# A change to a kernel

A Trainium2 kernel in raw Bass. Each change is traced through the code before it is run; then its result is given, and at the end why.

## The inputs

From the reference program:

~~~python
D_MODEL = 1024
BATCH = 1
SEQ = 512
DEPTH = 2
N_A_LAYERS = DEPTH // 2
N_B_LAYERS = DEPTH - N_A_LAYERS
EPS = 1e-5
N_MOD = 9
D_FF = 2816
FFN_HALF = 0.5
SSM_EXPAND = 2
D_INNER = SSM_EXPAND * D_MODEL
SSM_HEADDIM = 64
SSM_HEADS = D_INNER // SSM_HEADDIM
SSM_GROUPS = 8
SSM_STATE = 128
CONV_WIDTH = 4
CHUNK = 128
CONV_DIM = D_INNER + 2 * SSM_GROUPS * SSM_STATE
IN_PROJ_DIM = D_INNER + CONV_DIM + SSM_HEADS
ATT_HEADS = 16
KV_HEADS = 4
HEAD_DIM = 64
WINDOW = 128
kernel_name = "yoco_mamba2_swa_sink_macaron_adaln"
_drawn_inputs = setup_inputs
def setup_inputs(seed: int = 0) -> dict:
    key = jax.random.key(seed)
    ks = jax.random.split(key, 32)
    f32 = jnp.float32
    nrm = lambda k, shape, s: jax.random.normal(k, shape, f32) * s
    D = D_MODEL
    dt0 = jnp.exp(jax.random.uniform(ks[10], (N_A_LAYERS, SSM_HEADS), f32,
                                     np.log(1e-3), np.log(1e-1)))
    dt_bias = dt0 + jnp.log(-jnp.expm1(-dt0))
    return {
        "x": nrm(ks[0], (BATCH, SEQ, D), 1.0),
        "c": nrm(ks[1], (BATCH, D), 1.0),
        "ffn_norm_w": 1.0 + nrm(ks[2], (DEPTH, 2, D), 0.02),
        "ffn_w_gu": nrm(ks[3], (DEPTH, 2, D, 2 * D_FF), D ** -0.5),
        "ffn_w_down": nrm(ks[4], (DEPTH, 2, D_FF, D), D_FF ** -0.5),
        "mod_w": nrm(ks[5], (DEPTH, D, N_MOD * D), 0.5 * D ** -0.5),
        "mod_b": nrm(ks[6], (DEPTH, N_MOD * D), 0.02),
        "mix_norm_w": 1.0 + nrm(ks[7], (DEPTH, D), 0.02),
        "ssm_w_in": nrm(ks[8], (N_A_LAYERS, D, IN_PROJ_DIM), D ** -0.5),
        "ssm_conv_w": nrm(ks[9], (N_A_LAYERS, CONV_WIDTH, CONV_DIM), CONV_WIDTH ** -0.5),
        "ssm_conv_b": nrm(ks[11], (N_A_LAYERS, CONV_DIM), 0.02),
        "ssm_dt_bias": dt_bias,
        "ssm_a_log": jnp.log(jax.random.uniform(ks[12], (N_A_LAYERS, SSM_HEADS), f32, 1.0, 16.0)),
        "ssm_d": 1.0 + nrm(ks[13], (N_A_LAYERS, SSM_HEADS), 0.1),
        "ssm_norm_w": 1.0 + nrm(ks[14], (N_A_LAYERS, D_INNER), 0.02),
        "ssm_w_out": nrm(ks[15], (N_A_LAYERS, D_INNER, D), D_INNER ** -0.5),
        "kv_norm_w": 1.0 + nrm(ks[16], (D,), 0.02),
        "kv_mod_w": nrm(ks[17], (D, 2 * D), 0.5 * D ** -0.5),
        "kv_mod_b": nrm(ks[18], (2 * D,), 0.02),
        "w_kv": nrm(ks[19], (D, 2 * KV_HEADS * HEAD_DIM), D ** -0.5),
        "b_kv": nrm(ks[20], (2 * KV_HEADS * HEAD_DIM,), 0.02),
        "attn_w_q": nrm(ks[21], (N_B_LAYERS, D, ATT_HEADS * HEAD_DIM), D ** -0.5),
        "attn_b_q": nrm(ks[22], (N_B_LAYERS, ATT_HEADS * HEAD_DIM), 0.02),
        "attn_sinks": nrm(ks[23], (N_B_LAYERS, ATT_HEADS), 0.5),
        "attn_w_o": nrm(ks[24], (N_B_LAYERS, ATT_HEADS * HEAD_DIM, D), (ATT_HEADS * HEAD_DIM) ** -0.5),
        "attn_b_o": nrm(ks[25], (N_B_LAYERS, D), 0.02),
        "final_norm_w": 1.0 + nrm(ks[26], (D,), 0.02),
    }
def setup_inputs(seed=0):
    import zlib
    import numpy as np
    out = dict(_drawn_inputs(seed))
    spreads = {}
    factors = {'ffn_norm_w': 8.0,
     'mix_norm_w': 6.58,
     'ssm_conv_b': 21.217,
     'ssm_d': 200.0,
     'ssm_norm_w': 26.613,
     'kv_norm_w': 21.356,
     'kv_mod_b': 8.0,
     'b_kv': 64.0,
     'attn_b_q': 8.0,
     'attn_sinks': 200.0,
     'attn_b_o': 64.0,
     'final_norm_w': 23.397}
    for name, (base, spread) in spreads.items():
        noise = np.random.default_rng([zlib.crc32(name.encode()), seed]).standard_normal(out[name].shape)
        drawn = base * np.exp(spread * noise) if base else spread * noise
        out[name] = __import__('jax').numpy.asarray(drawn.astype(out[name].dtype))
    for name, factor in factors.items():
        out[name] = (out[name] * factor).astype(out[name].dtype)
    return out
~~~

## The kernel

This version passes the check below. Parts that the changes do not touch are left out, as marked.

~~~python
from contextlib import ExitStack
import concourse.bass as bass
from concourse import mybir
F32 = mybir.dt.float32
F32R = mybir.dt.float32r
ALU = mybir.AluOpType
ACT = mybir.ActivationFunctionType
AX = mybir.AxisListType
P = 128
D = 1024
T = 512
DT = D // P
# ... lines 13 to 15 left out
HEADS, GROUPS, HPG, HDIM = 32, 8, 4, 64
NCH = T // P
# ... lines 18 to 20 left out
RING = 4
ONE = 1
SLAB = 8 * P
GU_SLABS = 2 * FT
DOWN_SPJ = 3
FFN_SLABS = GU_SLABS + DOWN_SPJ * DT
IN_SLABS = 6 * GROUPS
OUT_SLABS = 2 * DT
# ... lines 29 to 32 left out
S_IN = S_FFN0 + FFN_SLABS
S_OUT = S_IN + IN_SLABS
S_FFN1 = S_OUT + OUT_SLABS
S_KV = S_FFN1 + FFN_SLABS
# ... lines 37 to 43 left out
NMOD = 20
# ... lines 45 to 56 left out
SSM_CONV = GROUPS * 4 * 5
# ... lines 58 to 61 left out
def trunk(nc, w_stream, w_mod, w_dt, x_in, c_in, cols_in, ssm_cols_in, ssm_rows_in, att_rows_in, out):
    ctx = ExitStack()
    with ctx:
        def sem(name):
            return ctx.enter_context(nc.semaphore(name))
        def sb(stack, name, shape, dt=F32):
            return stack.enter_context(nc.sbuf_tensor(name, shape, dt))
        ones = sb(ctx, "ones", [P, P])
# ... lines 70 to 72 left out
        mod = sb(ctx, "mod", [P, NMOD, DT])
# ... lines 74 to 78 left out
        h_hi = sb(ctx, "h_hi", [P, DT, T], F32R)
        h_lo = sb(ctx, "h_lo", [P, DT, T], F32R)
# ... lines 81 to 83 left out
        tmp = sb(ctx, "tmp", [P, 2, T])
        sumsq = sb(ctx, "sumsq", [P, T])
# ... lines 86 to 97 left out
        with ExitStack() as s:
            y_hi = sb(s, "y_hi", [P, 16, T], F32R)
            y_lo = sb(s, "y_lo", [P, 16, T], F32R)
            xs = sb(s, "xs", [P, 2, 2, T])
            bc = sb(s, "bc", [P, 2, 2, T])
            zs = sb(s, "zs", [P, 2, T])
            with ExitStack() as r:
                wdt = sb(r, "wdt", [P, DT, HEADS])
                wdt_hi = sb(r, "wdt_hi", [P, DT, HEADS], F32R)
                wdt_lo = sb(r, "wdt_lo", [P, DT, HEADS], F32R)
# ... lines 108 to 133 stand in the diff
            with ExitStack() as r:
                sb(r, "gap", [P, 2 * D])
                hkv_hi = sb(r, "hkv_hi", [P, DT, T], F32R)
                hkv_lo = sb(r, "hkv_lo", [P, DT, T], F32R)
            q_all = sb(s, "q_all", [P, DT, T])
            q_cur = sb(s, "q_cur", [P, 2, T])
            o_hi = sb(s, "o_hi", [P, DT, T], F32R)
# ... lines 141 to 150 left out
        bank = [ctx.enter_context(nc.psum_tensor(f"bank{i}", [P, T], F32)) for i in range(8)]
        raw_loaded = [sem(f"raw_loaded{i}") for i in range(RING)]
        w_hi, w_lo, slab_used = sem("w_hi"), sem("w_lo"), sem("slab_used")
        in_loaded, c_loaded, x_loaded = sem("in_loaded"), sem("c_loaded"), sem("x_loaded")
        ssm_loaded, att_loaded = sem("ssm_loaded"), sem("att_loaded")
        consts, c_ready = sem("consts"), sem("c_ready")
        mod_loaded = [sem("mod_loaded0"), sem("mod_loaded1")]
        first_loaded = [sem(f"first_loaded{i}") for i in range(8 * MOD_FIRST)]
        first_sq_ready = sem("first_sq_ready")
        mod_step, mod_col = sem("mod_step"), sem("mod_col")
        col_step = sem("col_step")
        half_done = sem("half_done")
        ss_step, sq_ready, x_ready, stat_done, rs_step = (
            sem("ss_step"), sem("sq_ready"), sem("x_ready"), sem("stat_done"), sem("rs_step"))
        t_ready, h_hi_ready, h_lo_ready = sem("t_ready"), sem("h_hi_ready"), sem("h_lo_ready")
        silu_done, a_ready, a_hi_ready, a_lo_ready = (
            sem("silu_done"), sem("a_ready"), sem("a_hi_ready"), sem("a_lo_ready"))
        out_ready, out_stored = sem("out_ready"), sem("out_stored")
# ... lines 169 to 172 left out
        def prep_hi(act, b4, l, width=SLAB):
            s = l % RING
            act.wait_ge(raw_loaded[s], 16 * (b4 + l // RING) + 16)
            act.wait_ge(slab_used, 4 * b4 + l + 1)
            nc.scalar.activation(w_hi_sb[:, s, 0:width], raw[:, s, 0:width], ACT.Copy).then_inc(w_hi, 1)
        def prep_lo(dve, b4, l, width=SLAB):
            s = l % RING
            dve.wait_ge(w_hi, 4 * b4 + l + 1)
            nc.vector.tensor_tensor(w_lo_sb[:, s, 0:width], raw[:, s, 0:width], w_hi_sb[:, s, 0:width],
                                    ALU.subtract).then_inc(w_lo, 1)
# ... lines 183 to 186 left out
        def use_slab(pe, b4, l, ps, m_hi, m_lo, k0=0, tiles=8, ktiles=8, ready=None):
            s = l % RING
            pe.wait_ge(w_lo, 4 * b4 + l + 1)
            for k in range(tiles):
                if ready is not None:
                    ready(k0 + k)
                w = slice(k * P, (k + 1) * P)
                mm = product3(ps, w_hi_sb[:, s, w], w_lo_sb[:, s, w], m_hi[:, k0 + k, :], m_lo[:, k0 + k, :],
                              k0 + k == 0, k0 + k == ktiles - 1)
            mm.then_inc(slab_used, 1)
        half = (slice(0, T // 2), slice(T // 2, T))
        h_before = (0, 8, 24, 40, 56, 64, 80)
        def x_before(st):
            return 9 * (st - 1)
        def rs_before(st):
            return 4 * st - 2 if st else 0
        def use_pair_half(pe, b4, l, banks, m_hi, m_lo, hf, ready=None):
            for k in range(8):
# ... lines 205 to 207 left out
                for q in range(2):
# ... lines 209 to 211 left out
                    mm = product3(banks[q][:, half[hf]], w_hi_sb[:, s, w], w_lo_sb[:, s, w],
# ... lines 213 to 215 left out
        def use_pair(pe, b4, l, banks, m_hi, m_lo, ready=None):
# ... lines 217 to 357 left out
        def project_scalar(act, n0, spj, st, last=False):
# ... lines 359 to 374 left out
        def project_vector(dve, n0, spj, gate, st, last=False, mod0=None):
# ... lines 376 to 441 left out
        def ffn_scalar(act, k, n0, st, mod0=None, halved=False, last=False):
            def turn(i, v, part, first=False):
                b4 = n0 // 4 + i
# ... lines 445 to 466 left out
        def ffn_vector(dve, k, n0, g, st, mod0, cols_before, halved=False, last=False):
            def turn(i, v, part, first=False):
                b4 = n0 // 4 + i
# ... lines 470 to 478 left out
                def leave(u):
                    f = 2 * i + u
                    dve.wait_ge(silu_done, FT * k + f + 1)
                    dve.wait_ge(slab_used, RING + 4 * b4 + 2 * u + 2)
                    dve.wait_ge(a_lo_ready, ONE + FT * k + f)
                    nc.vector.tensor_tensor(tmp[:, 1, :], tmp[:, 0, :], bank[2 * u + 1][:, :],
                                            ALU.mult).then_inc(a_ready, 1)
                    dve.wait_ge(a_hi_ready, FT * k + f + 1)
                    nc.vector.tensor_tensor(a_lo[:, f, :], tmp[:, 1, :], a_hi[:, f, :],
                                            ALU.subtract).then_inc(a_lo_ready, 1)
# ... lines 489 to 499 left out
                if part == 1:
                    mod_collect(dve, v)
            ffn_turns(dve, mod0, turn, halved)
            dve.wait_ge(mod_col, g + 1)
            nc.vector.tensor_scalar(gate_col[:, :], mod[:, g, :], 0.5, None, ALU.mult).then_inc(col_step, 1)
            dve.wait_ge(col_step, cols_before + 1)
            project_vector(dve, n0 + GU_SLABS, DOWN_SPJ, lambda j: gate_col[:, j:j + 1], st, last, down_mod(mod0))
        wdt_split, dtp_done, soft_act, soft_dve, dec_done = (
            sem("wdt_split"), sem("dtp_done"), sem("soft_act"), sem("soft_dve"), sem("dec_done"))
# ... lines 509 to 553 stand in the diff
            ready = lambda j: pe.wait_ge(h_lo_ready, h_before[1] + j + 1)
            use_pair_half(pe, n4, 0, bank[0:2], h_hi, h_lo, 0, ready)
            stat_tensor(pe, 1, 1)
            use_pair_half(pe, n4, 2, bank[2:4], h_hi, h_lo, 0)
            use_pair_half(pe, n4, 0, bank[0:2], h_hi, h_lo, 1, ready)
            pe.wait_ge(wdt_split, 2)
            for k in range(DT):
                mm = product3(bank[4][0:HEADS, :], wdt_hi[:, k, :], wdt_lo[:, k, :], h_hi[:, k, :], h_lo[:, k, :],
                              k == 0, k == DT - 1)
            mm.then_inc(dtp_done, 1)
            pe.wait_ge(soft_act, 1)
            pe.wait_ge(ssm_consts, 6)
            for c in range(NCH):
                mm = nc.tensor.transpose(bank[5][:, c * HEADS:(c + 1) * HEADS], rstd[0:HEADS, chunk[c]],
# ... lines 568 to 620 stand in the diff
            return v[:, g, t, tap:tap + 1]
        def conv_tile(pp, t):
            return xs[:, pp, t, :] if t < 2 else bc[:, pp, t - 2, :]
        def conv_scalar(act, g, pp, t, used, ps):
            act.wait_ge(slab_used, used)
            nc.scalar.activation(conv_tile(pp, t), ps, ACT.Identity, bias=conv_cols(g, t, 4),
                                 scale=conv_cols(g, t, 3)).then_inc(conv_init, 1)
        def conv_vector(dve, g, pp, t, ps):
            y = conv_tile(pp, t)
            dve.wait_ge(conv_init, 4 * g + t + 1)
            for back in range(1, 4):
                if back > 1:
                    dve.wait_ge(conv_step, 3 * (4 * g + t) + back - 1)
                nc.vector.scalar_tensor_tensor(y[:, back:], ps[:, 0:T - back], conv_cols(g, t, 3 - back),
                                               y[:, back:], ALU.mult, ALU.add).then_inc(conv_step, 1)
        def silu_tiles(act, g, pp, tiles):
# ... lines 637 to 642 stand in the diff
            nc.scalar.activation(wdt_hi[:, :, :], wdt[:, :, :], ACT.Copy).then_inc(wdt_split, 1)
            conv_scalar(act, 0, 0, 0, RING + S_IN + 1, bank[0][:, :])
            conv_scalar(act, 0, 0, 1, RING + S_IN + 2, bank[1][:, :])
            prep_hi(act, n4, 4)
            prep_hi(act, n4, 5)
            act.wait_ge(dtp_done, 1)
            nc.scalar.activation(rstd[0:HEADS, :], bank[4][0:HEADS, :], ACT.Copy).then_inc(soft_act, 1)
            act.wait_ge(soft_dve, 2)
            nc.scalar.activation(soft[:, 2, :], soft[:, 1, :], ACT.Exp).then_inc(soft_act, 1)
# ... lines 652 to 683 stand in the diff
                        z_copy(s - 1)
# ... lines 685 to 701 stand in the diff
                nc.scalar.activation(rstd[:, :], bank[7][:, :], ACT.Ln, bias=eps[:, 0:1],
                                     scale=1.0 / (2 * P)).then_inc(grs_step, 1)
                act.wait_ge(grs_step, 2 * g + 1)
                nc.scalar.activation(rstd[:, :], rstd[:, :], ACT.Exp, scale=-0.5).then_inc(grs_step, 1)
# ... lines 706 to 722 stand in the diff
                    square_half(act, 2, 0)
        def ssm_vector(dve):
            n4 = S_IN // 4
            dve.wait_ge(ssm_loaded, 48)
            step = [0]
            def link(ins):
                step[0] += 1
                ins.then_inc(soft_dve, 1)
                dve.wait_ge(soft_dve, step[0])
            dve.wait_ge(wdt_split, 1)
            nc.vector.tensor_tensor(wdt_lo[:, :, :], wdt[:, :, :], wdt_hi[:, :, :], ALU.subtract).then_inc(wdt_split, 1)
# ... lines 734 to 739 left out
            bias = ssm_rows[:, 0:HEADS].unsqueeze(1).broadcast_to([P, NCH, HEADS])
# ... lines 741 to 747 left out
            link(nc.vector.tensor_tensor(sv, e, na, ALU.mult))
            link(nc.vector.tensor_tensor(s2, sv, sv, ALU.mult))
            link(nc.vector.tensor_scalar(na, s2, 1.0 / 17, None, ALU.mult))
            for odd in (15, 13, 11, 9, 7, 5, 3):
                link(nc.vector.scalar_tensor_tensor(na, na, 1.0 / odd, s2, ALU.add, ALU.mult))
            link(nc.vector.scalar_tensor_tensor(na, na, 1.0, sv, ALU.add, ALU.mult))
            link(nc.vector.tensor_scalar(v, v, 0.0, None, ALU.max))
            link(nc.vector.scalar_tensor_tensor(dtv, na, 2.0, v, ALU.mult, ALU.add))
            dve.wait_ge(soft_act, 3)
            ea = ssm_rows[:, HEADS:2 * HEADS].unsqueeze(1).broadcast_to([P, NCH, HEADS])
# ... lines 758 to 872 stand in the diff
                    update_half(dve, bank[1], mod[:, M_GMA, j:j + 1], 0)
        k_ready, v_ready = sem("k_ready"), sem("v_ready")
        def kv_tensor(pe):
            n4 = S_KV // 4
            ready = lambda j: pe.wait_ge(h_lo_ready, h_before[3] + j + 1)
            for hf in range(2):
                use_pair_half(pe, n4, 0, bank[0:2], hkv_hi, hkv_lo, hf, ready)
                if hf == 0:
                    stat_tensor(pe, 3, 1)
                    pe.wait_ge(w_lo, 4 * n4 + 4)
                for c in range(2 * hf, 2 * hf + 2):
                    o = slice((c - 2 * hf) * 2 * P, (c - 2 * hf + 1) * 2 * P)
                    for k in range(DT):
                        w = slice(k * P, (k + 1) * P)
                        mm = product3(bank[2 + hf][:, o], hkv_hi[:, k, chunk[c]], hkv_lo[:, k, chunk[c]],
                                      w_hi_sb[:, 2:4, w], w_lo_sb[:, 2:4, w], k == 0, k == DT - 1)
            mm.then_inc(slab_used, 2)
        def kv_scalar(act):
            n4 = S_KV // 4
            norm_scalar(act, 4, M_SH1B, h_hi)
            for l in range(2):
                act.wait_ge(slab_used, RING + S_KV + l + 1)
                b = COLS["b_k"][0] + l
                nc.scalar.activation(k_all[:, l, :], bank[l][:, :], ACT.Identity, bias=cols[:, b:b + 1]).then_inc(k_ready, 1)
            prep_hi(act, n4, 4)
            prep_hi(act, n4, 5)
        def kv_vector(dve):
            n4 = S_KV // 4
# ... lines 901 to 905 left out
            dve.wait_ge(slab_used, RING + S_KV + 4)
            for l in range(2):
                nc.vector.tensor_tensor(v_all[:, 2 * l:2 * l + 2, :], bank[2 + l][:, :].rearrange("p (c d) -> p c d", c=2),
                                        att_rows[:, 0:KV * HDIM].unsqueeze(1).broadcast_to([P, 2, KV * HDIM]),
                                        ALU.add).then_inc(v_ready, 1)
        att_consts, bq_ready, q_ready, gb_step = sem("att_consts"), sem("bq_ready"), sem("q_ready"), sem("gb_step")
        pad_ready, q_cur_ready, scored = sem("pad_ready"), sem("q_cur_ready"), sem("scored")
# ... lines 913 to 916 left out
        def att_tensor(pe):
            ready = lambda j: pe.wait_ge(h_lo_ready, h_before[5] + j + 1)
# ... lines 919 to 927 left out
            def scores(kt, n):
# ... lines 929 to 935 left out
                for ab in range(2):
                    for b in range(2):
                        q0 = (2 * half + b) * P
                        mm = nc.tensor.matmul(bank[2 * half + ab][:, b * 2 * P:(b + 1) * 2 * P],
# ... lines 940 to 942 left out
            def turn(kt, n):
                half = n % 2
                pe.wait_ge(normed, 8 * kt + n + 1)
                for ab in range(2):
                    for b in range(2):
                        for part in range(2):
                            if half == 0 and b == 0 and part == 0:
                                continue
                            mm = nc.tensor.transpose(bank[4 + ab][:, (2 * b + part) * P:(2 * b + part + 1) * P],
# ... lines 952 to 1231 left out
        def _(dve):
# ... lines 1233 to 1264 left out
            for hf in range(2):
                dve.wait_ge(rs_step, rs_before(6) + 2 * hf + 2)
                for j in range(DT):
                    nc.vector.scalar_tensor_tensor(x[:, j, half[hf]], x[:, j, half[hf]], cols[:, w + j:w + j + 1],
                                                   rstd[:, half[hf]], ALU.mult, ALU.mult).then_inc(out_ready, 1)
                    if hf == 0 and j == 3:
                        dve.wait_ge(slab_used, RING + SLABS)
                        update_half(dve, bank[7], gate, 1)
        @block.tensor
        def _(pe):
            pe.wait_ge(slab_used, RING)
            for j in range(DT):
                pe.wait_ge(first_sq_ready, j + 1)
                mm = nc.tensor.matmul(bank[6][:, :], ones[:, :], first_sq[:, j, :], start=(j == 0), stop=(j == DT - 1))
            mm.then_inc(stat_done, 1)
# ... lines 1280 to 1287 left out
def lay_out(i):
# ... lines 1289 to 1304 left out
    z, xbc = tiles(w_in[:, :DIN]), tiles(w_in[:, DIN:DIN + DIN + 2 * GROUPS * P])
    def group_order(t, g):
        return [t[2 * g], t[2 * g + 1], t[16 + g], t[24 + g]]
    order = group_order(xbc, 0)
    for g in range(GROUPS):
        order += [z[2 * g], z[2 * g + 1]]
# ... lines 1311 to 1317 stand in the diff
        ffn(0, 0) + [np.stack(order), w_out.reshape(OUT_SLABS, P, SLAB)] + ffn(0, 1) + [tiles(i["w_kv"])] + ffn(1, 0)
        + [tiles(i["attn_w_q"][0][:, feats]), tiles(i["attn_w_o"][0][feats])] + ffn(1, 1))
    mods = np.concatenate([i["mod_w"][0], i["kv_mod_w"], i["mod_w"][1]], 1)
    w_mod = np.ascontiguousarray(mods.T).reshape(NMOD * DT, P, D)
    mod_b = np.concatenate([i["mod_b"][0], i["kv_mod_b"], i["mod_b"][1]])
    w_dt = np.ascontiguousarray(w_in[:, -HEADS:].reshape(DT, P, HEADS).transpose(1, 0, 2)).reshape(P, DT * HEADS)
    cols = np.concatenate([columns(v) for v in (
        mod_b, i["ffn_norm_w"][0, 0], i["ffn_norm_w"][0, 1], i["ffn_norm_w"][1, 0], i["ffn_norm_w"][1, 1],
        i["mix_norm_w"][0], i["mix_norm_w"][1], i["kv_norm_w"], i["final_norm_w"], i["attn_b_o"][0],
        i["attn_b_q"][0][feats], i["b_kv"][:KV * HDIM])], 1)
    taps = np.concatenate([i["ssm_conv_w"][0], i["ssm_conv_b"]], 0).reshape(5, 32, P)
    taps = np.stack([np.stack(group_order(taps.transpose(1, 2, 0), g)) for g in range(GROUPS)])
    ssm_cols = np.concatenate([taps.transpose(2, 0, 1, 3).reshape(P, SSM_CONV),
# ... lines 1331 to 1349 left out
~~~

## The check

Each version is built for the chip and then run in the instruction-level simulator with its race detector on. The run must end, and the outputs must be finite and agree with the reference within bounds. A version can fail by a data race, a semaphore race, a deadlock, NaN or inf, wrong values, a read of memory that it has not written, or a refusal by the build. The simulator fills memory that was never written with NaN and refuses most reads of bytes that still belong to an earlier tile.

## Change 1, to the kernel above

~~~diff
--- before.py
+++ after.py
@@ -108,26 +108,22 @@
                 ssm_rows = sb(r, "ssm_rows", [P, NROWS_S])
                 soft = sb(r, "soft", [P, 5, NCH * HEADS])
                 after = sb(r, "after", [P, P])
-            ta_hi = sb(s, "ta_hi", [P, HPG, P], F32R)
-            ta_lo = sb(s, "ta_lo", [P, HPG, P], F32R)
-            el = sb(s, "el", [P, HPG, P])
             x_pad = sb(s, "x_pad", [P, 2, 2, P])
-            state = sb(s, "state", [P, 2, 2, P])
+            el = sb(s, "el", [P, 2, HPG, P])
+            state = sb(s, "state", [P, 2, P])
+            sums = sb(s, "sums", [P, NCH, HPG, P])
+            decays = sb(s, "decays", [P, NCH - 1, 2, P])
             gm_t = sb(s, "gm_t", [P, P])
             b_tok = sb(s, "b_tok", [P, P])
             x_dec = sb(s, "x_dec", [P, HPG, HDIM])
-            after_r = sb(s, "after_r", [P, P], F32R)
-            ones_r = sb(s, "ones_r", [P, P], F32R)
             upto = sb(s, "upto", [P, P])
             ident = sb(s, "ident", [P, P])
             dt_tok = sb(s, "dt_tok", [P, NCH, HEADS])
             a_tok = sb(s, "a_tok", [P, NCH, HEADS])
             dd_tok = sb(s, "dd_tok", [P, NCH, HEADS])
-            a_hi_tok = sb(s, "a_hi_tok", [P, NCH, HEADS], F32R)
-            a_lo_tok = sb(s, "a_lo_tok", [P, NCH, HEADS], F32R)
+            nacs = sb(s, "nacs", [P, NCH * HEADS])
+            cd_all = sb(s, "cd_all", [P, NCH * HEADS])
             ssm_cols = sb(s, "ssm_cols", [P, NSSM])
-            chunk_dec = sb(s, "chunk_dec", [P, HPG])
-            ee = sumsq[:, :].rearrange("p (h l) -> p h l", h=HPG)
         with ExitStack() as s:
             k_all = sb(s, "k_all", [P, 2, T])
             v_all = sb(s, "v_all", [P, NCH, KV * HDIM])
@@ -509,45 +505,47 @@
         ssm_consts = sem("ssm_consts")
         z_read, conv_init, conv_step = sem("z_read"), sem("conv_init"), sem("conv_step")
         silu_x, silu_z = sem("silu_x"), sem("silu_z")
-        ta_ready, turned, seg_ready, sum_ready = sem("ta_ready"), sem("turned"), sem("seg_ready"), sem("sum_ready")
-        el_ready, ee_ready = sem("el_ready"), sem("ee_ready")
-        cd_ready = sem("cd_ready")
+        nacs_ready, sums_turned, rows_ready, rows_stored = (
+            sem("nacs_ready"), sem("sums_turned"), sem("rows_ready"), sem("rows_stored"))
+        ends_ready, ends_spread, cd_ready = sem("ends_ready"), sem("ends_spread"), sem("cd_ready")
+        sums_loaded, decays_loaded = sem("sums_loaded"), sem("decays_loaded")
+        turned, el_ready, xd_ready = sem("turned"), sem("el_ready"), sem("xd_ready")
         g_ready, mixed, y_done, st_done, state_ready = (
             sem("g_ready"), sem("mixed"), sem("y_done"), sem("st_done"), sem("state_ready"))
-        gate_step, gsq_ready, gstat_done, grs_step = (
-            sem("gate_step"), sem("gsq_ready"), sem("gstat_done"), sem("grs_step"))
+        state_step, y_step = sem("state_step"), sem("y_step")
+        gate_ready, gsq_ready, gsum_ready, gstat_done, grs_step = (
+            sem("gate_ready"), sem("gsq_ready"), sem("gsum_ready"), sem("gstat_done"), sem("grs_step"))
         yn_ready, y_hi_ready, y_lo_ready = sem("yn_ready"), sem("y_hi_ready"), sem("y_lo_ready")
         cb = bank[4][:, 3 * P:4 * P]
         chunk = [slice(c * P, (c + 1) * P) for c in range(NCH)]
+        last_group = GROUPS - 1
+        sums_rows = nc.dram_tensor("sums_rows", (NCH, GROUPS, HPG * P), F32, kind="Internal").ap()
+        decay_rows = nc.dram_tensor("decay_rows", (NCH, GROUPS, 2, 2, P), F32, kind="Internal").ap()
+        def y_bank(c, t=None):
+            v = bank[2 + c // 2][:, :].rearrange("p (c t l) -> p c t l", c=2, t=2)[:, c % 2, :, :]
+            return v if t is None else v[:, t, :]
         def scan_a_tensor(pe, g, pp, c):
             if c == 0:
                 pe.wait_ge(silu_x, 4 * g + 4)
             for i in range(2):
                 nc.tensor.transpose(bank[4][:, i * P:(i + 1) * P], xs[:, pp, i, chunk[c]], ident[:, :])
-            nc.tensor.transpose(bank[4][:, 2 * P:3 * P], bc[:, pp, 0, chunk[c]], ident[:, :])
+            if c < NCH - 1:
+                nc.tensor.transpose(bank[4][:, 2 * P:3 * P], bc[:, pp, 0, chunk[c]], ident[:, :])
             nc.tensor.matmul(cb, bc[:, pp, 0, chunk[c]], bc[:, pp, 1, chunk[c]], start=True, stop=True).then_inc(turned, 1)
-            pe.wait_ge(ta_ready, 4 * g + c + 1)
-            for n, (tri, ready) in enumerate(((after_r, seg_ready), (ones_r, sum_ready))):
-                for part in (ta_hi, ta_lo):
-                    mm = nc.tensor.matmul(bank[5 + n][:, :], tri[:, :], part[:, :, :].rearrange("p h l -> p (h l)"),
-                                          start=(part is ta_hi), stop=(part is ta_lo))
-                mm.then_inc(ready, 1)
-        def scan_b_tensor(pe, g, c):
+        def scan_b_tensor(pe, g, pp, c):
             pe.wait_ge(mixed, 4 * g + c + 1)
             if c:
                 pe.wait_ge(state_ready, 3 * g + c)
+                for pair in range(2):
+                    nc.tensor.matmul(bank[5][:, chunk[pair]], state[:, pair, :], bc[:, pp, 1, chunk[c]],
+                                     start=True, stop=True)
             for pair in range(2):
-                ps = bank[2 + pair][:, chunk[c]]
                 for r in range(2):
-                    mm = nc.tensor.matmul(ps, x_pad[:, r, pair, :], el[:, 2 * pair + r, :],
-                                          start=(r == 0), stop=(c == 0 and r == 1))
-                if c:
-                    for r in range(2):
-                        mm = nc.tensor.matmul(ps, state[:, r, pair, :], ee[:, 2 * pair + r, :],
-                                              start=False, stop=(r == 1))
+                    mm = nc.tensor.matmul(y_bank(c, pair), x_pad[:, r, pair, :], el[:, c % 2, 2 * pair + r, :],
+                                          start=(r == 0), stop=(r == 1))
             mm.then_inc(y_done, 1)
             if c < NCH - 1:
-                nc.tensor.matmul(bank[7][:, 0:HPG * HDIM], b_tok[:, :], x_dec[:, :, :].rearrange("p h d -> p (h d)"),
+                nc.tensor.matmul(bank[6][:, 0:HPG * HDIM], b_tok[:, :], x_dec[:, :, :].rearrange("p h d -> p (h d)"),
                                  start=True, stop=True).then_inc(st_done, 1)
         def ssm_tensor(pe):
             n4 = S_IN // 4
@@ -568,53 +566,70 @@
                                          ident[0:HEADS, 0:HEADS])
             mm.then_inc(dtp_done, 1)
             use_pair_half(pe, n4, 2, bank[2:4], h_hi, h_lo, 1)
-            pe.wait_ge(soft_dve, SOFT_A + 1)
-            nc.tensor.matmul(bank[5][:, 0:NCH * HEADS], after[:, :], a_tok[:, :, :].rearrange("p c h -> p (c h)"),
-                             start=True, stop=True).then_inc(dec_done, 1)
-            def group(i, pp, last=False):
-                g = 2 * i + pp
-                b4 = n4 + 1 + 3 * i
-                def slab(s):
-                    if s < 2:
+            def sum_decays(k):
+                if k == 4:
+                    pe.wait_ge(soft_dve, SOFT_A + 1)
+                    a = a_tok[:, :, :].rearrange("p c h -> p (c h)")
+                    nc.tensor.matmul(bank[5][:, 0:NCH * HEADS], after[:, :], a, start=True, stop=True)
+                    nc.tensor.matmul(bank[6][:, 0:NCH * HEADS], upto[:, :], a, start=True, stop=True).then_inc(dec_done, 1)
+            def turn_sums(k):
+                if k == 1:
+                    pe.wait_ge(nacs_ready, 1)
+                    nc.tensor.transpose(bank[6][:, P:2 * P], nacs[:, :], ident[:, :]).then_inc(sums_turned, 1)
+                if k == 7:
+                    pe.wait_ge(ends_ready, 1)
+                    nc.tensor.matmul(bank[6][:, 2 * P:3 * P], ones[:, :], gm_t[:, :], start=True,
+                                     stop=True).then_inc(ends_spread, 1)
+            def group(g):
+                pp = g % 2
+                last = g == last_group
+                def slab(s, ready=None):
+                    if g == 0 and s < 2:
+                        pe.wait_ge(conv_step, 3 * (s + 1))
+                    elif s < 2:
                         pe.wait_ge(conv_step, 3 * (4 * g + 3 + s))
                     elif s < 4:
                         pe.wait_ge(z_read, 2 * g + s - 1)
                     else:
                         pe.wait_ge(conv_step, 3 * (4 * g + 1 + s))
-                    use_slab(pe, b4, 6 * pp + s, bank[s % 2][:, :], h_hi, h_lo)
-                slab(0)
+                    use_slab(pe, n4 + 1, 6 * g + s, bank[s % 2][:, :], h_hi, h_lo, ready=ready)
+                slab(0, sum_decays if g == 0 else None)
+                if g == 0:
+                    slab(1, turn_sums)
                 scan_a_tensor(pe, g, pp, 0)
-                slab(1)
+                if g:
+                    slab(1)
                 for c in range(NCH):
                     if c and not last:
                         slab(c + 1)
                     if c in (1, 2) and last:
                         pe.wait_ge(z_read, 2 * g + c)
                         pe.wait_ge(y_lo_ready, ONE + 8)
-                        use_slab(pe, b4, 6 * pp + c + 1, bank[c - 1][:, :], y_hi, y_lo, 0, 8, 16)
-                    scan_b_tensor(pe, g, c)
+                        use_slab(pe, S_OUT // 4, c - 1, bank[c - 1][:, :], y_hi, y_lo, 0, 8, 16)
+                    scan_b_tensor(pe, g, pp, c)
                     if c < NCH - 1:
                         scan_a_tensor(pe, g, pp, c + 1)
                 if not last:
                     slab(5)
-                for t in range(2):
-                    pe.wait_ge(gsq_ready, 2 * g + t + 1)
-                    mm = nc.tensor.matmul(bank[7][:, :], ones[:, :], zs[:, t, :], start=(t == 0), stop=(t == 1))
-                mm.then_inc(gstat_done, 1)
-            with pe.Fori(0, GROUPS // 2 - 1) as i:
-                group(i, 0)
-                group(i, 1)
-            group(GROUPS // 2 - 1, 0)
-            group(GROUPS // 2 - 1, 1, last=True)
-            for j in range(2):
-                use_slab(pe, S_OUT // 4, 2 + j, bank[j][:, :], y_hi, y_lo, 8, 8, 16,
+                else:
+                    use_slab(pe, S_OUT // 4, 2, bank[4][:, :], y_hi, y_lo, 0, 8, 16)
+                pe.wait_ge(gsum_ready, g + 1)
+                nc.tensor.matmul(bank[7][:, :], ones[:, :], zs[:, 0, :], start=True, stop=True).then_inc(gstat_done, 1)
+                if last:
+                    use_slab(pe, S_OUT // 4, 3, bank[6][:, :], y_hi, y_lo, 0, 8, 16)
+            for g in range(GROUPS):
+                group(g)
+            for j in range(4):
+                use_slab(pe, S_OUT // 4, 4 + j, out_bank(j), y_hi, y_lo, 8, 8, 16,
                          lambda f: pe.wait_ge(y_lo_ready, ONE + f + 1))
-            for j in range(2, DT - 1):
-                pe.wait_ge(x_ready, x_before(2) + j - 1)
+            for j in range(4, DT - 1):
+                pe.wait_ge(x_ready, x_before(2) + (j - 3 if j < 6 else j - 1))
                 for part in range(2):
-                    use_slab(pe, S_OUT // 4, 2 * j + part, bank[j % 2][:, :], y_hi, y_lo, 8 * part, 8, 16)
+                    use_slab(pe, S_OUT // 4, 2 * j + part, out_bank(j), y_hi, y_lo, 8 * part, 8, 16)
             pe.wait_ge(x_ready, x_before(2) + DT - 2)
             last_tile_tensor(pe, S_OUT + 2 * (DT - 1), 2, (bank[1], bank[7]), y_hi, y_lo, 16, 2, 7)
+        def out_bank(j):
+            return bank[(0, 1, 4, 6)[j] if j < 4 else j % 2][:, :]
         SOFT_A = 17
         def conv_cols(g, t, tap):
             v = ssm_cols[:, 0:SSM_CONV].rearrange("p (g t k) -> p g t k", g=GROUPS, t=4)
@@ -637,6 +652,14 @@
             for t in tiles:
                 act.wait_ge(conv_step, 3 * (4 * g + t + 1))
                 nc.scalar.activation(conv_tile(pp, t), conv_tile(pp, t), ACT.Silu).then_inc(silu_x, 1)
+        def load_sums(act, g):
+            act.dma_start(sums[:, :, :, :].rearrange("p c h l -> p c (h l)"),
+                          sums_rows[:, g, :].partition_broadcast(P)).then_inc(sums_loaded, 16)
+        def load_decays(act, g):
+            for r in range(2):
+                for c in range(1, NCH):
+                    act.dma_start(decays[r * HDIM:(r + 1) * HDIM, c - 1, :, :],
+                                  decay_rows[c, g, :, r, :].partition_broadcast(HDIM)).then_inc(decays_loaded, 16)
         def ssm_scalar(act):
             n4 = S_IN // 4
             act.wait_ge(ssm_loaded, 48)
@@ -652,32 +675,50 @@
             nc.scalar.activation(ssm_rows[:, HEADS:2 * HEADS], ssm_rows[:, HEADS:2 * HEADS], ACT.Exp).then_inc(soft_act, 1)
             conv_scalar(act, 0, 0, 2, RING + S_IN + 3, bank[2][:, :])
             conv_scalar(act, 0, 0, 3, RING + S_IN + 4, bank[3][:, :])
-            silu_tiles(act, 0, 0, range(4))
             act.wait_ge(dec_done, 1)
-            nc.scalar.activation(a_hi_tok[:, :, :], a_tok[:, :, :], ACT.Copy)
-            nc.scalar.activation(after_r[:, :], after[:, :], ACT.Copy)
-            nc.scalar.activation(ones_r[:, :], ones[:, :], ACT.Copy)
             nc.scalar.activation(dd_tok[:, :, :].rearrange("p c h -> p (c h)"), bank[5][:, 0:NCH * HEADS],
                                  ACT.Exp).then_inc(soft_act, 1)
-            def group(i, pp, last=False):
-                g = 2 * i + pp
-                b4 = n4 + 1 + 3 * i
-                used = RING + 4 * b4 + 6 * pp
+            act.wait_ge(sums_turned, 1)
+            nc.scalar.activation(tmp[:, 1, 0:P], bank[6][:, P:2 * P], ACT.Copy, scale=-1.0).then_inc(rows_ready, 1)
+            nc.scalar.activation(tmp[:, 1, P:2 * P], bank[6][:, P:2 * P], ACT.Exp, scale=-1.0).then_inc(rows_ready, 1)
+            act.wait_ge(rows_ready, 2)
+            act.dma_start(sums_rows.rearrange("c g (h l) -> (c g h) l", h=HPG), tmp[:, 1, 0:P]).then_inc(rows_stored, 16)
+            act.dma_start(decay_rows.rearrange("c g q r l -> (c g q r) l"), tmp[:, 1, P:2 * P]).then_inc(rows_stored, 16)
+            silu_tiles(act, 0, 0, range(4))
+            act.wait_ge(rows_stored, 32)
+            load_sums(act, 0)
+            load_decays(act, 0)
+            def group(g):
+                pp = g % 2
+                last = g == last_group
+                l0 = 4 + 6 * g
+                used = RING + S_IN + l0
                 def z_copy(t):
                     act.wait_ge(slab_used, used + t + 1)
                     if t == 0:
                         act.wait_ge(gstat_done, ONE + g)
                     nc.scalar.activation(zs[:, t, :], bank[t][:, :], ACT.Copy).then_inc(z_read, 1)
                 def scan(c):
-                    act.wait_ge(seg_ready, 4 * g + c + 1)
-                    nc.scalar.activation(el[:, :, :].rearrange("p h l -> p (h l)"), bank[5][:, :],
-                                         ACT.Exp).then_inc(el_ready, 1)
-                    act.wait_ge(sum_ready, 4 * g + c + 1)
-                    nc.scalar.activation(sumsq[:, :], bank[6][:, :],
-                                         ACT.Exp).then_inc(ee_ready, 1)
+                    u = 4 * g + c
+                    if u > 1:
+                        act.wait_ge(y_done, u - 1)
+                    act.wait_ge(sums_loaded, 16 * (g + 1))
+                    for h in range(HPG):
+                        k = c * HEADS + HPG * g + h
+                        op = nc.scalar.activation(el[:, c % 2, h, :], sums[:, c, h, :], ACT.Exp, bias=nacs[:, k:k + 1])
+                    op.then_inc(el_ready, 1)
+                def skip():
+                    act.wait_ge(y_lo_ready, ONE + 2 * g)
+                    act.wait_ge(silu_x, 4 * g + 2)
+                    if g == 0:
+                        act.wait_ge(ends_ready, 1)
+                    for t in range(2):
+                        k = SSM_CONV + 2 * g + t
+                        nc.scalar.activation(tmp[:, t, :], xs[:, pp, t, :], ACT.Copy,
+                                             scale=ssm_cols[:, k:k + 1]).then_inc(xd_ready, 1)
                 for s in range(6):
-                    if 1 < s < (4 if last else 6):
-                        prep_hi(act, b4, 6 * pp + s + 2)
+                    if 1 < s < 6:
+                        prep_hi(act, n4, l0 + s + 2)
                     if not last and s >= 3:
                         conv_scalar(act, g + 1, 1 - pp, s - 3, used + s, bank[(s - 3) % 2][:, :])
                     if 1 <= s <= 2:
@@ -685,17 +726,21 @@
                     if 1 <= s <= 4:
                         scan(s - 1)
                     if s == 1:
-                        prep_hi(act, b4, 6 * pp + 2)
-                        prep_hi(act, b4, 6 * pp + 3)
+                        prep_hi(act, n4, l0 + 2)
+                        prep_hi(act, n4, l0 + 3)
+                        skip()
+                if not last:
+                    act.wait_ge(el_ready, 4 * g + 4)
+                    load_sums(act, g + 1)
                 for t in range(2):
                     act.wait_ge(z_read, 2 * g + t + 1)
                     nc.scalar.activation(zs[:, t, :], zs[:, t, :], ACT.Silu).then_inc(silu_z, 1)
                 if not last:
                     silu_tiles(act, g + 1, 1 - pp, range(2))
-                for t in range(2):
-                    act.wait_ge(gate_step, 4 * g + 2 * t + 2)
-                    nc.scalar.activation(zs[:, t, :], tmp[:, t, :], ACT.Square).then_inc(gsq_ready, 1)
+                act.wait_ge(gate_ready, g + 1)
+                nc.scalar.activation(zs[:, :, :], tmp[:, :, :], ACT.Square).then_inc(gsq_ready, 1)
                 if not last:
+                    load_decays(act, g + 1)
                     conv_scalar(act, g + 1, 1 - pp, 3, used + 6, bank[1][:, :])
                     silu_tiles(act, g + 1, 1 - pp, range(2, 4))
                 act.wait_ge(gstat_done, ONE + g + 1)
@@ -706,17 +751,11 @@
                 for t in range(2):
                     act.wait_ge(yn_ready, 2 * g + t + 1)
                     nc.scalar.activation(y_hi[:, 2 * g + t, :], tmp[:, t, :], ACT.Copy).then_inc(y_hi_ready, 1)
-            with act.Fori(0, GROUPS // 2 - 1) as i:
-                group(i, 0)
-                group(i, 1)
-            group(GROUPS // 2 - 1, 0)
-            group(GROUPS // 2 - 1, 1, last=True)
+            for g in range(GROUPS):
+                group(g)
             for j in range(DT):
-                if j < 2:
-                    prep_hi(act, S_OUT // 4, 4 + j)
-                else:
-                    prep_hi(act, S_OUT // 4, 2 * j + 2)
-                    prep_hi(act, S_OUT // 4, 2 * j + 3)
+                for l in ((6 + j,) if j < 4 else (2 * j + 2, 2 * j + 3)):
+                    prep_hi(act, S_OUT // 4, l)
                 if j < DT - 1:
                     square(act, 2, j)
                 else:
@@ -758,115 +797,115 @@
             nc.vector.scalar_tensor_tensor(a_tok[:, :, :], dt_tok[:, :, :], -1.0, ea, ALU.mult, ALU.mult).then_inc(soft_dve, 1)
             dve.wait_ge(soft_dve, SOFT_A + 1)
             conv_vector(dve, 0, 0, 2, bank[2])
+            dve.wait_ge(dec_done, 1)
+            nc.vector.tensor_scalar(nacs[:, :], bank[6][:, 0:NCH * HEADS], -1.0, None, ALU.mult).then_inc(nacs_ready, 1)
             conv_vector(dve, 0, 0, 3, bank[3])
             dve.wait_ge(soft_act, 4)
-            nc.vector.tensor_tensor(a_lo_tok[:, :, :], a_tok[:, :, :], a_hi_tok[:, :, :], ALU.subtract).then_inc(soft_dve, 1)
             nc.vector.tensor_tensor(dd_tok[:, :, :], dd_tok[:, :, :], dt_tok[:, :, :], ALU.mult).then_inc(soft_dve, 1)
             nc.vector.memset(x_pad[:, :, :, :], 0.0).then_inc(soft_dve, 1)
-            nc.vector.memset(state[:, :, :, :], 0.0).then_inc(soft_dve, 1)
-            dve.wait_ge(soft_dve, SOFT_A + 5)
             dve.wait_ge(ssm_consts, 6)
+            dve.wait_ge(rows_ready, 2)
+            nc.vector.tensor_scalar(gm_t[:, :], ident[:, :], tmp[:, 1, 2 * P - 1:2 * P], None,
+                                    ALU.mult).then_inc(ends_ready, 1)
+            dve.wait_ge(ends_spread, 1)
+            nc.vector.tensor_copy(cd_all[:, :], bank[6][:, 2 * P:3 * P]).then_inc(cd_ready, 1)
+            dve.wait_ge(soft_dve, SOFT_A + 3)
+            dve.wait_ge(cd_ready, 1)
             def by_head(tok, c, g):
                 return tok[:, c, :].rearrange("p (g h) -> p g h", h=HPG)[:, g, :]
-            def decays(g, c):
-                u = upto[:, :].unsqueeze(1).broadcast_to([P, HPG, P])
-                for ta, tok in ((ta_hi, a_hi_tok), (ta_lo, a_lo_tok)):
-                    a = by_head(tok, c, g).unsqueeze(2).broadcast_to([P, HPG, P])
-                    op = nc.vector.tensor_tensor(ta[:, :, :], u, a, ALU.mult)
-                op.then_inc(ta_ready, 1)
-            def group(i, pp, last=False):
-                g = 2 * i + pp
-                b4 = n4 + 1 + 3 * i
+            def group(g):
+                pp = g % 2
+                last = g == last_group
+                l0 = 4 + 6 * g
                 def mix(c):
                     dve.wait_ge(turned, 4 * g + c + 1)
                     xt = bank[4][:, 0:2 * P].rearrange("p (q r d) -> p q r d", q=2, r=2)
                     dt = by_head(dt_tok, c, g).rearrange("p (q r) -> p q r", q=2)
+                    nc.vector.tensor_tensor(gm_t[:, :], cb, upto[:, :], ALU.mult).then_inc(g_ready, 1)
                     for r in range(2):
                         nc.vector.tensor_tensor(x_pad[:, r, :, r * HDIM:(r + 1) * HDIM], xt[:, :, r, :],
                                                 dt[:, :, r].unsqueeze(2).broadcast_to([P, 2, HDIM]), ALU.mult)
-                    dd = by_head(dd_tok, c, g).unsqueeze(2).broadcast_to([P, HPG, HDIM])
-                    nc.vector.tensor_tensor(x_dec[:, :, :], bank[4][:, 0:2 * P].rearrange("p (h d) -> p h d", h=HPG), dd,
-                                            ALU.mult)
-                    nc.vector.tensor_copy(b_tok[:, :], bank[4][:, 2 * P:3 * P])
-                    nc.vector.tensor_tensor(gm_t[:, :], cb, upto[:, :], ALU.mult).then_inc(g_ready, 1)
+                    if c < NCH - 1:
+                        dd = by_head(dd_tok, c, g).unsqueeze(2).broadcast_to([P, HPG, HDIM])
+                        nc.vector.tensor_tensor(x_dec[:, :, :], bank[4][:, 0:2 * P].rearrange("p (h d) -> p h d", h=HPG),
+                                                dd, ALU.mult)
+                        nc.vector.tensor_copy(b_tok[:, :], bank[4][:, 2 * P:3 * P])
                     dve.wait_ge(g_ready, 4 * g + c + 1)
                     dve.wait_ge(el_ready, 4 * g + c + 1)
-                    nc.vector.tensor_tensor(el[:, :, :], el[:, :, :], gm_t[:, :].unsqueeze(1).broadcast_to([P, HPG, P]),
-                                            ALU.mult)
-                    dve.wait_ge(ee_ready, 4 * g + c + 1)
-                    nc.vector.tensor_copy(chunk_dec[:, :], ee[:, :, P - 1]).then_inc(cd_ready, 1)
-                    dve.wait_ge(cd_ready, 4 * g + c + 1)
-                    nc.vector.tensor_tensor(ee[:, :, :], ee[:, :, :],
-                                            bc[:, pp, 1, chunk[c]].unsqueeze(1).broadcast_to([P, HPG, P]),
-                                            ALU.mult).then_inc(mixed, 1)
+                    e = el[:, c % 2, :, :]
+                    nc.vector.scalar_tensor_tensor(e, e, 1.0, gm_t[:, :].unsqueeze(1).broadcast_to([P, HPG, P]),
+                                                   ALU.min, ALU.mult).then_inc(mixed, 1)
                 def carry(c):
-                    dve.wait_ge(st_done, 3 * g + c + 1)
-                    dve.wait_ge(mixed, 4 * g + c + 1)
-                    for h in range(HPG):
-                        r = h % 2
-                        cur = state[:, r, h // 2, r * HDIM:(r + 1) * HDIM]
-                        new = bank[7][:, h * HDIM:(h + 1) * HDIM]
-                        if c == 0:
-                            last_op = nc.vector.tensor_copy(cur, new)
-                        else:
-                            last_op = nc.vector.scalar_tensor_tensor(cur, cur, chunk_dec[:, h:h + 1], new,
-                                                                     ALU.mult, ALU.add)
-                    last_op.then_inc(state_ready, 1)
+                    new = bank[6][:, 0:HPG * HDIM]
+                    flat = state[:, :, :].rearrange("p q n -> p (q n)")
+                    if c:
+                        cd = cd_all[:, c * HEADS + HPG * g:c * HEADS + HPG * (g + 1)].unsqueeze(2)
+                        heads = flat.rearrange("p (h d) -> p h d", h=HPG)
+                        dve.wait_ge(y_done, 4 * g + c + 1)
+                        nc.vector.tensor_tensor(heads, heads, cd.broadcast_to([P, HPG, HDIM]),
+                                                ALU.mult).then_inc(state_step, 1)
+                        dve.wait_ge(state_step, 2 * g + c)
+                        dve.wait_ge(st_done, 3 * g + c + 1)
+                        nc.vector.tensor_tensor(flat, flat, new, ALU.add).then_inc(state_ready, 1)
+                    else:
+                        dve.wait_ge(st_done, 3 * g + 1)
+                        nc.vector.tensor_copy(flat, new).then_inc(state_ready, 1)
                     dve.wait_ge(state_ready, 3 * g + c + 1)
+                def gather(c):
+                    t = tmp[:, :, chunk[c]]
+                    if c == 0:
+                        dve.wait_ge(xd_ready, 2 * g + 2)
+                    dve.wait_ge(y_done, 4 * g + c + 1)
+                    nc.vector.tensor_tensor(t, t, y_bank(c), ALU.add).then_inc(y_step, 1)
+                    if c:
+                        d = decays[:, c - 1, :, :]
+                        dve.wait_ge(decays_loaded, 96 * (g + 1))
+                        nc.vector.tensor_tensor(d, d, bank[5][:, 0:2 * P].rearrange("p (q l) -> p q l", q=2),
+                                                ALU.mult).then_inc(y_step, 1)
+                        dve.wait_ge(y_step, 10 * g + 3 * c)
+                        nc.vector.tensor_tensor(t, t, d, ALU.add).then_inc(y_step, 1)
                 for s in range(6):
-                    if 1 < s < (4 if last else 6):
-                        prep_lo(dve, b4, 6 * pp + s + 2)
+                    if 1 < s < 6:
+                        prep_lo(dve, n4, l0 + s + 2)
                     if not last and s >= 3:
                         conv_vector(dve, g + 1, 1 - pp, s - 3, bank[(s - 3) % 2])
                     if 2 <= s <= 4:
                         carry(s - 2)
+                        gather(s - 2)
                     if 1 <= s <= 4:
                         mix(s - 1)
-                    if 1 <= s <= 3:
-                        decays(g, s)
                     if s == 1:
-                        prep_lo(dve, b4, 6 * pp + 2)
-                        prep_lo(dve, b4, 6 * pp + 3)
-                dve.wait_ge(y_done, 4 * g + NCH)
+                        prep_lo(dve, n4, l0 + 2)
+                        prep_lo(dve, n4, l0 + 3)
+                gather(NCH - 1)
                 dve.wait_ge(silu_z, 2 * g + 2)
-                dve.wait_ge(y_lo_ready, ONE + 2 * g)
-                for t in range(2):
-                    nc.vector.scalar_tensor_tensor(tmp[:, t, :], xs[:, pp, t, :],
-                                                   ssm_cols[:, bass.ds(2 * g + (SSM_CONV + t), 1)],
-                                                   bank[2 + t][:, :], ALU.mult, ALU.add).then_inc(gate_step, 1)
-                    dve.wait_ge(gate_step, 4 * g + 2 * t + 1)
-                    nc.vector.tensor_tensor(tmp[:, t, :], tmp[:, t, :], zs[:, t, :], ALU.mult).then_inc(gate_step, 1)
+                dve.wait_ge(y_step, 10 * g + 10)
+                nc.vector.tensor_tensor(tmp[:, :, :], tmp[:, :, :], zs[:, :, :], ALU.mult).then_inc(gate_ready, 1)
                 if not last:
                     conv_vector(dve, g + 1, 1 - pp, 3, bank[1])
-                    decays(g + 1, 0)
+                dve.wait_ge(gsq_ready, g + 1)
+                nc.vector.tensor_tensor(zs[:, 0, :], zs[:, 0, :], zs[:, 1, :], ALU.add).then_inc(gsum_ready, 1)
                 dve.wait_ge(grs_step, 2 * g + 2)
+                dve.wait_ge(gate_ready, g + 1)
                 for t in range(2):
-                    dve.wait_ge(gate_step, 4 * g + 2 * t + 2)
-                    nc.vector.scalar_tensor_tensor(tmp[:, t, :], tmp[:, t, :],
-                                                   ssm_cols[:, bass.ds(2 * g + (SSM_CONV + 16 + t), 1)],
+                    k = SSM_CONV + 16 + 2 * g + t
+                    nc.vector.scalar_tensor_tensor(tmp[:, t, :], tmp[:, t, :], ssm_cols[:, k:k + 1],
                                                    rstd[:, :], ALU.mult, ALU.mult).then_inc(yn_ready, 1)
                 for t in range(2):
                     dve.wait_ge(y_hi_ready, 2 * g + t + 1)
                     nc.vector.tensor_tensor(y_lo[:, 2 * g + t, :], tmp[:, t, :], y_hi[:, 2 * g + t, :],
                                             ALU.subtract).then_inc(y_lo_ready, 1)
-            decays(0, 0)
-            with dve.Fori(0, GROUPS // 2 - 1) as i:
-                group(i, 0)
-                group(i, 1)
-            group(GROUPS // 2 - 1, 0)
-            group(GROUPS // 2 - 1, 1, last=True)
+            for g in range(GROUPS):
+                group(g)
             dve.wait_ge(y_lo_ready, ONE + 16)
             clear_sum(dve)
             for j in range(DT):
-                if j < 2:
-                    prep_lo(dve, S_OUT // 4, 4 + j)
-                else:
-                    prep_lo(dve, S_OUT // 4, 2 * j + 2)
-                    prep_lo(dve, S_OUT // 4, 2 * j + 3)
+                for l in ((6 + j,) if j < 4 else (2 * j + 2, 2 * j + 3)):
+                    prep_lo(dve, S_OUT // 4, l)
                 add_square(dve, 2, j)
                 if j < DT - 1:
-                    dve.wait_ge(slab_used, RING + S_OUT + (3 + j if j < 2 else 2 * j + 2))
-                    nc.vector.scalar_tensor_tensor(x[:, j, :], bank[j % 2][:, :], mod[:, M_GMA, j:j + 1], x[:, j, :],
+                    dve.wait_ge(slab_used, RING + S_OUT + (5 + j if j < 4 else 2 * j + 2))
+                    nc.vector.scalar_tensor_tensor(x[:, j, :], out_bank(j), mod[:, M_GMA, j:j + 1], x[:, j, :],
                                                    ALU.mult, ALU.add).then_inc(x_ready, 1)
                 else:
                     dve.wait_ge(half_done, 2)
@@ -1311,7 +1350,7 @@
         if g < GROUPS - 1:
             order += group_order(xbc, g + 1)
     w_out = cut(tiles(i["ssm_w_out"][0]), 2)
-    w_out = w_out[[0, 2, 1, 3] + list(range(4, OUT_SLABS))]
+    w_out = w_out[[0, 2, 4, 6, 1, 3, 5, 7] + list(range(8, OUT_SLABS))]
     heads = [8 * kt + 4 * ab + tt for kt in range(2) for tt in range(4) for ab in range(2)]
     feats = np.concatenate([np.arange(HDIM) + h * HDIM for h in heads])
     stream = np.concatenate(
~~~

### Trace

1. The hunks, in order.
- SBUF: drops `ta_*`, `after_r`, `ones_r`, `a_hi/lo_tok`, `chunk_dec`, `ee`; halves `state`; doubles `el`; adds `sums`, `decays`, `nacs`, `cd_all`.
- New semaphores, two DRAM tensors, `y_bank` on banks 2/3; the state product goes to bank 5, the new state to bank 6.
- PE: `sum_decays` and `turn_sums` inside slabs 0 and 1; unrolled groups; `out_bank` = 0, 1, 4, 6.
- ACT: broadcast DMAs, `Exp` with bias `nacs`, `skip` into `tmp`, one `Square`.
- DVE: `nacs`, `cd_all`, new `mix`, `carry`, `gather`, gate.
- Output loops and `w_out` order.

2. Does SBUF hold the new scope? Bytes per partition. Live throughout and printed: `h_hi`+`h_lo` 32768, `tmp` 4096, `sumsq` 2048, `ones` 512, `mod` 640. The declarations of `raw`, `w_hi_sb`, `w_lo_sb`, `x`, `rstd` and `cols` are left out, but their printed uses fix the sizes: the ring buffers take 4 slots × 1024 × 4 = 16384 each (49152), `x[:, j, :]` 16384, `rstd` 2048. All are in use during the SSM phase. Sum 107648.
SSM head: `y_hi`+`y_lo` 65536, `xs` 8192, `bc` 8192, `zs` 4096 = 86016. The `r` scope closes and its bytes are reused.
Old tail: 4096+2048+2048+2048+512+512+1024+512+512+512+512+1536+1024+768+16 = 17680. Old sum 211344, and 212312 with the 242 columns of `cols` (968).
New tail: `x_pad` 2048, `el` 4096, `state` 1024, `sums` 8192, `decays` 3072, `gm_t` 512, `b_tok` 512, `x_dec` 1024, `upto` 512, `ident` 512, three token tables 1536, `nacs` 512, `cd_all` 512, `ssm_cols` 768 = 24832. New sum 218496, and 219464 with `cols`.
The Trainium skill, "SBUF — State Buffer", states 224 KiB active and about 208 KiB (212992 bytes) usable once the descriptor scratch is reserved. The passing version's sum sits about 700 bytes under that figure. The new one grows by 7152 and exceeds it by about 6500. The allocation does not fit.

3. Reused bytes. If `ssm_rows` holds the 64 columns its printed uses need, the closed scope spans 6400 bytes: `x_pad` lies on `wdt`/`wdt_hi`, `el` on `wdt_lo`, `ssm_rows`, `soft` and part of `after`, `state` on the rest. The last read of `after` increments `dec_done`; ACT waits `dec_done` before any `el` write. The `x_pad` memset follows `dve.wait_ge(dec_done, 1)`. `state` is first filled whole by `tensor_copy(flat, new)`. Nothing stale is read.

4. Prologue on bank 6. PE writes columns 0:128 (`dec_done`), DVE reads them (`nacs_ready`), PE transposes into 128:256 (`sums_turned`), ACT reads twice (`rows_ready` 2), DVE builds `gm_t` (`ends_ready`), PE writes 256:384 (`ends_spread`), DVE copies (`cd_ready`). The chain is serial. A cycle? `nacs_ready` needs `conv_init` 3, which needs slab 2, used before `group(0)`. `ends_ready` needs `soft_act` 4, posted before ACT waits `sums_turned`. `soft_dve` ends at 18 + 2 = `SOFT_A + 3`. No cycle.

5. `tmp`. The stores read `tmp[:, 1, 0:256]`; `act.wait_ge(rows_stored, 32)` precedes both the loads and `skip`. DVE's read of column 255 is covered by `act.wait_ge(ends_ready, 1)`. For g = 3, `skip` waits `y_lo_ready` 7, the two `y_lo` writes of group 2 included. The normalising write follows `dve.wait_ge(gsq_ready, g + 1)`, so the `Square` has read `tmp`. Ordered.

6. DMA counts. `sums_loaded` gains 16 per group and the reload waits `el_ready` 4g+4. `decays_loaded` gains 6 × 16 = 96; the reload follows `gate_ready`, which follows `y_step` 10g+10. Only full totals are awaited. `y_step` for g = 0: c=0 gives 1; c=1 gives 2, 3, waits 3, then 4; c=3 gives 8, 9, waits 9, then 10. The counts agree.

7. Scan buffers. `el[c % 2]` at u = 2 waits `y_done` 1, the reader u = 0; at u = 31 it waits 30. Bank 5 is read in `gather(c-1)`, whose `y_step` wait precedes `mix(c)`, and `scan_b` waits `mixed`. Bank 2 is shared by c = 0 and 1: `gather(0)` comes before `mix(1)` on DVE, which posts the `mixed` that PE awaits. Bank 6 is rewritten after `state_ready` 3g+c. `carry(c)` scales `state` after `y_done` 4g+c+1. `state_step` gains two per group, matching `2 * g + c`. `x_pad` is rewritten after `turned`, a matmul behind its readers; the Trainium skill, "TensorE: Matmul & The Clock Gate", states that matmuls start and end in program order. These close.

8. Output slabs. Last group: l0 = 46, prepared up to 53 = S_OUT+5; the loop continues 6..9, then 10..17. Slab 2 enters bank 4 after `mixed` 32; slab 3 enters bank 6 after `gsum_ready` 8. j=4 reuses bank 0 after `x_ready` +1, j=5 bank 1 after +2, j=6 bank 0 after +5, j=7 bank 1 after +6. DVE at j=3 waits slab 7, at j=4 slab 9. The order `[0, 2, 4, 6, 1, 3, 5, 7]` gives four first halves, then four second halves. `add_square` and `last_tile_tensor` are left out. Consistent.

9. Layouts. Column k = 32c+4g+h of `nacs` becomes row `(c g h)`; `(c g q r)` matches h = 2q+r. Bank 5 has partitions (r, d) per pair, as `decays` has. `cd_all[:, k]` is the exponential of the chunk total. The indices match.

10. Range of the new `Exp`. It evaluates `sums[l] + nacs[s]` for all s and l with no mask. For l < s the argument is the positive sum of dt·A between them. `mix_norm_w` is scaled by 6.58, so the dt pre-activation has a spread near 6.6 and dt averages above 1. With A up to 16 over up to 127 tokens the argument reaches hundreds or thousands, far past 88. `el` therefore holds +inf. The old form had argument 0 in masked places. `ALU.min` with 1.0 turns inf into 1 before the multiply by `gm_t`, so no NaN reaches the output, yet an inf appears on the way in group 0.

11. Weighing. Two findings stand. The space total of step 2, about 219.5 KB against 213.0 KB, is met at allocation, before any instruction runs and on every schedule. It would be wrong only if the scratch were not reserved, as 224 KiB would hold it. The inf of step 10 is met at run time and ranks second. No race, miscount or cycle was found. The forecast is a refusal by the build for lack of SBUF space.

Verdict before the run: the build refuses it (chance of passing: 10 in 100).

### Result

The version produced NaN or inf.

~~~text
NonfiniteError: dt.float32@sums_set:[[2048, 128], [1, 128]]_acted has 5971 nonfinite elements, 36.444091796875%
~~~

## Trying a fix

Step 10 found it: the row step 2048 and 128 columns are one `sums[:, c, h, :]`, and 5971 of 16384 entries overflow in `ACT.Exp` with `bias=nacs`. A repair must bound the argument at zero before `Exp`; `ALU.min` comes too late.

~~~diff
--- before.py
+++ after.py
@@ -511,4 +511,5 @@
         sums_loaded, decays_loaded = sem("sums_loaded"), sem("decays_loaded")
         turned, el_ready, xd_ready = sem("turned"), sem("el_ready"), sem("xd_ready")
+        gap_ready = sem("gap_ready")
         g_ready, mixed, y_done, st_done, state_ready = (
             sem("g_ready"), sem("mixed"), sem("y_done"), sem("st_done"), sem("state_ready"))
@@ -680,6 +681,6 @@
                                  ACT.Exp).then_inc(soft_act, 1)
             act.wait_ge(sums_turned, 1)
-            nc.scalar.activation(tmp[:, 1, 0:P], bank[6][:, P:2 * P], ACT.Copy, scale=-1.0).then_inc(rows_ready, 1)
-            nc.scalar.activation(tmp[:, 1, P:2 * P], bank[6][:, P:2 * P], ACT.Exp, scale=-1.0).then_inc(rows_ready, 1)
+            nc.scalar.activation(tmp[:, 1, 0:P], bank[6][:, P:2 * P], ACT.Copy).then_inc(rows_ready, 1)
+            nc.scalar.activation(tmp[:, 1, P:2 * P], bank[6][:, P:2 * P], ACT.Exp).then_inc(rows_ready, 1)
             act.wait_ge(rows_ready, 2)
             act.dma_start(sums_rows.rearrange("c g (h l) -> (c g h) l", h=HPG), tmp[:, 1, 0:P]).then_inc(rows_stored, 16)
@@ -706,6 +707,9 @@
                     for h in range(HPG):
                         k = c * HEADS + HPG * g + h
-                        op = nc.scalar.activation(el[:, c % 2, h, :], sums[:, c, h, :], ACT.Exp, bias=nacs[:, k:k + 1])
-                    op.then_inc(el_ready, 1)
+                        op = nc.scalar.activation(el[:, c % 2, h, :], sums[:, c, h, :], ACT.Relu, bias=nacs[:, k:k + 1],
+                                                  scale=-1.0)
+                    op.then_inc(gap_ready, 1)
+                    act.wait_ge(gap_ready, u + 1)
+                    nc.scalar.activation(el[:, c % 2, :, :], el[:, c % 2, :, :], ACT.Exp, scale=-1.0).then_inc(el_ready, 1)
                 def skip():
                     act.wait_ge(y_lo_ready, ONE + 2 * g)
@@ -799,5 +803,5 @@
             conv_vector(dve, 0, 0, 2, bank[2])
             dve.wait_ge(dec_done, 1)
-            nc.vector.tensor_scalar(nacs[:, :], bank[6][:, 0:NCH * HEADS], -1.0, None, ALU.mult).then_inc(nacs_ready, 1)
+            nc.vector.tensor_scalar(nacs[:, :], bank[6][:, 0:NCH * HEADS], 1.0, None, ALU.mult).then_inc(nacs_ready, 1)
             conv_vector(dve, 0, 0, 3, bank[3])
             dve.wait_ge(soft_act, 4)
~~~

With `nacs` holding the plain running sum, `Relu` yields the non-negative gap and zero in masked places, so `Exp` with scale -1.0 stays within 1. The stored rows keep their values, since both signs change together. `gap_ready` rises once per scan and orders the in-place `Exp`; no SBUF is added. The remaining risks are one more semaphore and the rounding of a difference of large sums, which the infinity had hidden. Both look smaller than the cured fault. Chance of passing: 77 in 100.

The patched version passed the check.

The run confirms that bounding the argument before `Exp` is enough for this check; it did not test the patched version on a chip. The patch cures the overflow and keeps the change, at the price of a `Relu` pass and the `gap_ready` wait. "must bound the argument at zero" is too strong: with `ALU.min` kept, any bound from 0 up to about 88 would do. `ALU.min` is now redundant, and `nacs` no longer holds negated sums.

## Why change 1 failed

The deciding rule comes from the message: an activation's own result must be finite, whatever follows it. The earlier kernel masked before `Exp`, through `upto` in `ta_hi` and `ta_lo` and through `after_r`, so its argument never exceeded 0. In the patched version exp(min(0, x)) equals min(1, exp(x)), so the values after `ALU.min` are meant to be the same.

On a chip the `ALU.min` with 1.0 would likely clamp the large value before the multiply by `gm_t`, so likely only the checker objects (not run).

The trace in hindsight. Step 10 found the fault: "an inf appears on the way in group 0". Step 2 outranked it with "The allocation does not fit", and step 11 adopted that. The sums recount (17680, 24832, growth 7152), but step 2 assumed that the 212992-byte figure from the Trainium skill, "SBUF — State Buffer", is the limit this build enforces on its total. No printed line shows that reservation at work, and the new sum of 219464 lies below the 229376 active bytes. The runs show that the build accepted the allocation, so the space finding was no fault. Step 11's "It would be wrong only if the scratch were not reserved" also claims too much, since the total rests on sizes inferred for declarations that are left out. Such a refusal should have ranked below the overflow, which the unmasked `Exp` and the factor 6.58 on `mix_norm_w` made near certain. Step 3's address overlaps were likewise assumed, not printed. Its "The last read of `after` increments `dec_done`" is inexact: the increment sits on the next matmul, which reads `upto`, and covers the read of `after` only through program order.

To carry over. When a change moves a mask or clamp from before an `Exp` to after it, bound the argument in the masked places with the real input scales, since the check rejects inf in the activation's own result. Rank such a finding above an SBUF total that rests on inferred sizes and on a limit that no printed line shows the build to enforce.
